# A change to a kernel

A Trainium2 kernel in raw Bass. Each change is traced through the code before it is run; then its result is given, and at the end why.

## The inputs

From the reference program:

~~~python
D_MODEL = 1024
BATCH = 1
SEQ = 4096
DEPTH = 1
CHUNK = 64
HEAD_DIM = 64
A_HEADS = 8
A_LEFT_CHUNKS = 8
A_BAND = (A_LEFT_CHUNKS + 1) * CHUNK
REL_CLIP = 128
B_HEADS = 8
B_KV_HEADS = 2
WINDOW = 128
B_LEFT_CHUNKS = WINDOW // CHUNK - 1
ROPE_THETA = 500000.0
ROT_DIM = HEAD_DIM // 4
D_A = A_HEADS * HEAD_DIM
D_B = B_HEADS * HEAD_DIM
D_BKV = B_KV_HEADS * HEAD_DIM
D_MIX = D_A + D_B
IN_SPLITS = (D_A, D_A, D_A, D_A, D_B, D_BKV, D_BKV, D_B)
D_IN = sum(IN_SPLITS)
PLE_DIM = 256
DN_ALPHA = (2 * DEPTH) ** 0.25
DN_BETA = (8 * DEPTH) ** -0.25
LN_EPS = 1e-5
kernel_name = "hybrid_chunked_relbias_swa_sink_deepnorm"
_drawn_inputs = setup_inputs
def setup_inputs(seed: int = 0) -> dict:
    key = jax.random.key(seed)
    ks = jax.random.split(key, 12)
    f32 = jnp.float32
    x = jax.random.normal(ks[0], (BATCH, SEQ, D_MODEL), f32)
    p = jax.random.normal(ks[1], (DEPTH, BATCH, SEQ, PLE_DIM), f32)
    positions = jnp.broadcast_to(jnp.arange(SEQ, dtype=jnp.int32)[None, :], (BATCH, SEQ))
    col_scales = (1.0, 1.0, DN_BETA, 1.0, 1.0, 1.0, DN_BETA, 1.0)
    col_scale = jnp.concatenate([jnp.full((n,), sc, f32) for n, sc in zip(IN_SPLITS, col_scales)])
    w_in = jax.random.normal(ks[2], (DEPTH, D_MODEL, D_IN), f32) * (D_MODEL ** -0.5) * col_scale
    rel_bias = jax.random.normal(ks[3], (DEPTH, A_HEADS, 2 * REL_CLIP + 1), f32) * 0.1
    sinks = jax.random.normal(ks[4], (DEPTH, B_HEADS), f32) * 0.5
    w_out = jax.random.normal(ks[5], (DEPTH, D_MIX, D_MODEL), f32) * (D_MIX ** -0.5) * DN_BETA
    ln_g = 1.0 + 0.02 * jax.random.normal(ks[6], (DEPTH, D_MODEL), f32)
    ln_b = 0.02 * jax.random.normal(ks[7], (DEPTH, D_MODEL), f32)
    w_ple_proj = jax.random.normal(ks[8], (DEPTH, PLE_DIM, D_MODEL), f32) * (PLE_DIM ** -0.5)
    w_ple_gate = jax.random.normal(ks[9], (DEPTH, D_MODEL, D_MODEL), f32) * (D_MODEL ** -0.5)
    return {"x": x, "p": p, "positions": positions, "w_in": w_in, "rel_bias": rel_bias,
            "sinks": sinks, "w_out": w_out, "ln_g": ln_g, "ln_b": ln_b,
            "w_ple_proj": w_ple_proj, "w_ple_gate": w_ple_gate}
def setup_inputs(seed=0):
    import zlib
    import numpy as np
    out = dict(_drawn_inputs(seed))
    spreads = {}
    factors = {'rel_bias': 22.336, 'sinks': 31.967, 'w_out': 2.887, 'ln_g': 7.508, 'ln_b': 7.858}
    for name, (base, spread) in spreads.items():
        noise = np.random.default_rng([zlib.crc32(name.encode()), seed]).standard_normal(out[name].shape)
        drawn = base * np.exp(spread * noise) if base else spread * noise
        out[name] = __import__('jax').numpy.asarray(drawn.astype(out[name].dtype))
    for name, factor in factors.items():
        out[name] = (out[name] * factor).astype(out[name].dtype)
    return out
~~~

## The kernel

This version passes the check below. Parts that the changes do not touch are left out, as marked.

~~~python
import numpy as np
import concourse.bass as bass
from concourse import mybir
from contextlib import ExitStack
D_MODEL, SEQ, CHUNK, HEAD = 1024, 4096, 64, 64
A_HEADS, A_LEFT, REL_CLIP = 8, 8, 128
B_HEADS, B_KV = 8, 2
THETA, ROT = 500000.0, 16
PLE = 256
LN_EPS = 1e-5
ALPHA = 2.0 ** 0.25
SCALE = HEAD ** -0.5
MASKED = -1e30
P = 128
# ... lines 15 to 18 left out
COL_BK, COL_V = 2560, 2688
# ... lines 20 to 24 left out
PAIRS = (("qk", 0), ("qk", 256), ("qk", 512), ("bq", 2048), ("qk", 768), ("g", 1024), ("g", 1280), ("bq", 2304), ("g", 1536),
         ("g", 1792))
BK = len(PAIRS)
# ... lines 28 to 36 left out
NBW = BAND * P
# ... lines 38 to 42 left out
PT_SLOTS = 4
# ... lines 44 to 46 left out
B_HALF = SEQ // 2
B_UNITS = B_HALF // (4 * CHUNK)
B_ALL = B_HEADS * B_UNITS
B_DOUBLES = B_ALL // 2
B_DRAIN = 9
B_RECIP0 = 6 * B_UNITS + 3
B_RECIP1 = 8 * B_UNITS + 7
# ... lines 54 to 85 left out
def mixes_at(g, s):
    found = []
    for a in range(1, BK):
        for op, at in enumerate((place(g, a, 2) - 7, place(g, a, 2) - 6, place(g, a, 2) - 6, place(g, a, 5) - 7)):
# ... lines 90 to 115 left out
def outs_at(a, i):
    return [(b, o) for b in (a - 1, a) if b >= 0 for o, at in enumerate(out_slots(b)) if at == (a, i)]
def turns_at(a, i):
    return [(b, o) for b in (a - 1, a) if b >= 0 for o, at in enumerate(turn_slots(b)) if at == (a, i)]
# ... lines 120 to 125 left out
def b_unit(u):
    kv, half, i = u // (4 * B_UNITS), u // (2 * B_UNITS) % 2, u // 2 % B_UNITS
    return 2 * kv + u % 2, half, i
def b_column(u):
    pair, s, i = b_unit(u)
    return s * P + pair * B_HALF // CHUNK + 4 * i
# ... lines 132 to 136 left out
def build(nc, x_blocks, x, pT, pos, w_blocks, w_values, rel_rev, sinks, w_out, w_gate, w_ple, ln_g, ln_b, rope_const, out):
# ... lines 138 to 140 left out
    with ctx:
        def sem(name):
            return ctx.enter_context(nc.semaphore(name))
# ... lines 144 to 155 left out
        psum = ctx.enter_context(nc.psum_tensor("psum", [P, 8, 512], f32))
        ident = ctx.enter_context(nc.sbuf_tensor("ident", [P, P], f32))
        sink_sb = ctx.enter_context(nc.sbuf_tensor("sink_sb", [P, 2, 4], f32))
        small = ctx.enter_context(nc.sbuf_tensor("small", [P, 64], f32))
        credit = ctx.enter_context(nc.sbuf_tensor("credit", [P, 8], f32))
        a_sum = ctx.enter_context(nc.sbuf_tensor("a_sum", [P, 2, NT], f32))
# ... lines 162 to 164 left out
        def sb(name, shape, dt=f32):
            return stage.enter_context(nc.sbuf_tensor(name, shape, dt))
        KH = KT // 2
# ... lines 168 to 181 left out
        xs_lo_b = sb("xs_lo_b", [P, 3, KH, TB], f32r)
        wop_hi, wop_lo = (sb(n, [P, W_RING, KH, P], f32r) for n in ("wop_hi", "wop_lo"))
        w_raw = sb("w_raw", [P, 7, KH, P])
        snap = sb("snap", [P, 7, TB])
        stage_out = sb("stage_out", [P, OUT_SLOTS, 2, TB])
        swap = sb("swap", [P, 2, TB])
        trig = sb("trig", [P, 2, 2, TB])
        rope_c = sb("rope_c", [P, 2])
        work = trig[:, 0, :, :]
        bias_row = trig[0:A_HEADS, 1, 0, 0:384]
        stage.close()
        x_hi = {"X11": xs_hi_a[:, 0], "X21": xs_hi_a[:, 1], "T1": xs_hi_b[:, 0], "X22": xs_hi_b[:, 1],
                "T2": xt_hi[:, 0], "T3": xt_hi[:, 1], "T4": xt_hi[:, 2]}
        x_lo = {"X11": xs_lo_a[:, 0], "X21": xs_lo_b[:, 0], "T1": xs_lo_b[:, 1], "X22": xs_lo_b[:, 2],
                "T2": xt_lo[:, 0], "T3": xt_lo[:, 1], "T4": xt_lo[:, 2]}
        first_raw = {"X11": x_raw_a[:, 0], "X12": x_raw_a[:, 1], "X21": x_raw_b[:, 0], "X22": x_raw_b[:, 1],
                     "T3": x_raw_a[:, 1], "T2": x_raw_a[:, 0], "T4": x_raw_b[:, 0], "T1": x_raw_a[:, 0]}
        next_raw = {"X11": x_raw_a[:, 0], "X12": x_raw_a[:, 1], "X21": x_raw_b[:, 0], "X22": x_raw_b[:, 1],
                    "T3": x_raw_a[:, 1], "T2": x_raw_a[:, 1], "T4": x_raw_b[:, 0], "T1": x_raw_a[:, 0]}
        def x_raw(g, name):
            return (next_raw if g else first_raw)[name]
        X_OF = ("X11", "X21", "T2", "T1", "T3", "X22", "T4")
        def a22(a):
            return x_raw_b[:, 1, 0, :].rearrange("p (k m) -> p k m", m=P) if a in (2, 4, 6, 8) else w_raw[:, 6, :, :]
        def v_raw(k):
            return v_raw_a[:, k, :] if k < 6 else v_raw_b[:, k - 6, :]
        aq_hi, aq_lo = (sb(n, [P, 2, SEQ], f32r) for n in ("aq_hi", "aq_lo"))
        ak = sb("ak", [P, 2, SEQ], f32r)
        av = sb("av", [P, 2, NT, P], f32r)
        prob = sb("prob", [P, RING, NBW])
        pt_hi = sb("pt_hi", [P, PT_SLOTS, BAND + 1, 2 * P], f32r)
        sb("bias_above", [P, 2560])
        bias = sb("bias", [P, 2, NBW])
        pt_lo = sb("pt_lo", [P, PT_SLOTS, BAND + 1, 2 * P], f32r)
        y_a = sb("y_a", [P, QSLOTS, TB])
        recip_t = sb("recip_t", [P, 2, P])
        a_recip = sb("a_recip", [P, A_HEADS * NT])
        stage.close()
        bq = sb("bq", [P, 2, 2 * B_HALF], f32r)
        bk_hi = sb("bk_hi", [P, 2, CHUNK + B_HALF], f32r)
        strip_a = sb("strip_a", [P, 3, D_MODEL])
        sb("strip_a_end", [P, 896])
        bk_lo = sb("bk_lo", [P, 2, CHUNK + B_HALF], f32r)
        strip_b = sb("strip_b", [P, 3, D_MODEL])
# ... lines 226 to 231 stand in the diff
        recipb_t = sb("recipb_t", [P, 2, P])
        stage.close()
        wo_hi, wo_lo = (sb(n, [P, KT, D_MODEL], f32r) for n in ("wo_hi", "wo_lo"))
        wg_hi, wg_lo = (sb(n, [P, KT, D_MODEL], f32r) for n in ("wg_hi", "wg_lo"))
        wp_hi = sb("wp_hi", [P, 2, D_MODEL], f32r)
        wp_raw = under("wp_raw", [P, 2, D_MODEL])
        wp_lo = sb("wp_lo", [P, 2, D_MODEL], f32r)
        below = ExitStack()
        strip_c = below.enter_context(nc.sbuf_tensor("strip_c", [P, 5, D_MODEL], f32))
        below.close()
        hT_hi, hT_lo = (sb(n, [P, KT, P], f32r) for n in ("hT_hi", "hT_lo"))
        sg = sb("sg", [P, D_MODEL])
        lng, lnb = (sb(n, [P, D_MODEL]) for n in ("lng", "lnb"))
        p_raw = sb("p_raw", [P, 2, 2, P])
        p_hi, p_lo = (sb(n, [P, 2, 2, P], f32r) for n in ("p_hi", "p_lo"))
        sb("b_end", [P, 256])
        y_two = sb("y_two", [P, 2, KT, P])
        y_raw = sb("y_raw", [P, 2, KT, P])
        g_c = sb("g_c", [P, 2, KT, P])
        r_c = sb("r_c", [P, KT, P])
        y_hi, y_lo = (sb(n, [P, KT, P], f32r) for n in ("y_hi", "y_lo"))
        h = [sb(f"h{i}", [P, D_MODEL]) for i in range(3)]
        stage.close()
        def strip(n):
            slot = STRIP_SLOT[n]
            if slot < 3:
                return strip_a[:, slot, :]
            if slot < 6:
                return strip_b[:, slot - 3, :]
            if slot < 11:
                return strip_c[:, slot - 6, :]
            if slot < 13:
                return h[slot - 10][:, :]
            return wp_raw[:, slot - 13, :]
        def strip_uses(n):
            return STRIP_SLOT[:n + 1].count(STRIP_SLOT[n])
        setup = sem("setup")
        ident_ready = sem("ident_ready")
        consts_loaded, rel_loaded = sem("consts_loaded"), sem("rel_loaded")
        setup_stored = sem("setup_stored")
        setup_step = sem("setup_step")
        bias_stored = sem("bias_stored")
        p_over = sem("p_over")
        x_loaded = {n: sem(f"x_loaded_{n}") for n in ("X11", "X12", "X21", "X22")}
        x_hi_done, x_split = sem("x_hi_done"), sem("x_split")
        x_mixed = sem("x_mixed")
        w_loaded = [sem(f"w_loaded{i}") for i in range(4)]
        w_mixed, w_hi_done, w_split = sem("w_mixed"), sem("w_hi_done"), sem("w_split")
        v_loaded, v_hi_done, v_split = sem("v_loaded"), sem("v_hi_done"), sem("v_split")
        prod_done, snap_done, sum_done = sem("prod_done"), sem("snap_done"), sem("sum_done")
        unit_act, unit_done = sem("unit_act"), sem("unit_done")
        unit_stored = [sem(f"unit_stored{i}") for i in range(OUT_SLOTS)]
        rope_step, rope_done = sem("rope_step"), sem("rope_done")
        trig_loaded = sem("trig_loaded")
        first_loaded = [sem(f"first_loaded{i}") for i in range(PARTS)]
        job_loaded = [sem(f"job_loaded{i}") for i in range(2)]
        scores_done, scores_used = sem("scores_done"), sem("scores_used")
        exp_done, recip_ready = sem("exp_done"), sem("recip_ready")
        probsT_done, probsT_hi, probsT_split = sem("probsT_done"), sem("probsT_hi"), sem("probsT_split")
        values_done, y_copied = sem("values_done"), sem("y_copied")
        y_stored = [sem(f"y_stored{i}") for i in range(QSLOTS)]
        recipT_done, recipT_copied, recip_stored = sem("recipT_done"), sem("recipT_copied"), sem("recip_stored")
        bq_loaded = [sem(f"bq_loaded{i}") for i in range(JB)]
# ... lines 295 to 301 stand in the diff
        by_half_copied = sem("by_half_copied")
        by_stored = [sem(f"by_stored{i}") for i in range(4)]
        cw_loaded = [sem(f"cw_loaded{i}") for i in range(STRIPS)]
        cw_hi_done, cw_split = sem("cw_hi_done"), sem("cw_split")
        ln_loaded = sem("ln_loaded")
        y_two_loaded, y_loaded, g_loaded, p_loaded = ([sem(f"{n}_loaded{i}") for i in range(2)]
                                                      for n in ("y_two", "y", "g", "p"))
        r_loaded = sem("r_loaded")
        y_joined, g_scaled, y_ready = sem("y_joined"), sem("g_scaled"), sem("y_ready")
        xn_loaded = [sem(f"xn_loaded{i}") for i in range(3)]
        y_hi_done, y_split = sem("y_hi_done"), sem("y_split")
        p_hi_done, p_split = sem("p_hi_done"), sem("p_split")
        mix_done, h_done = sem("mix_done"), sem("h_done")
        hT_done, hT_hi_done, hT_split = sem("hT_done"), sem("hT_hi_done"), sem("hT_split")
        ple_done, gate_done, sig_done = sem("ple_done"), sem("gate_done"), sem("sig_done")
        ple_gated, h2_done = sem("ple_gated"), sem("h2_done")
        ln_step, normalized, scaled = sem("ln_step"), sem("normalized"), sem("scaled")
        shifted = sem("shifted")
        last_scaled, last_shifted = sem("last_scaled"), sem("last_shifted")
        inverse_done, root_done = sem("inverse_done"), sem("root_done")
        out_stored = [sem(f"out_stored{i}") for i in range(3)]
        def x_ready(eng, g, name, h):
            if name in x_loaded:
                eng.wait_ge(x_loaded[name], 16 * (g + 1))
            else:
                order = ("T3", "T2", "T4", "T1") if g == 0 else ("T3", "T2", "T1", "T4")
                eng.wait_ge(x_mixed, 8 * g + 2 * order.index(name) + h + 1)
        def x_combine(dve, g, name, h):
            kh = slice(2 * h, 2 * h + 2)
            if name == "T3":
                for n in ("X12", "X22"):
                    dve.wait_ge(x_loaded[n], 16 * (g + 1))
                a, b, op = "X22", "X12", ALU.subtract
            elif name == "T2":
                dve.wait_ge(x_split, x_at(g, "X11" if g == 0 else "T3") + h + 1)
                x_ready(dve, g, "X11", h)
                x_ready(dve, g, "T3", h)
                a, b, op = "T3", "X11", ALU.add
            elif name == "T1":
                dve.wait_ge(x_split, x_at(g, "T2" if g == 0 else "X11") + h + 1)
                x_ready(dve, g, "T4" if g == 0 else "T2", h)
                a, b, op = "X22", "T2", ALU.subtract
# ... lines 344 to 392 left out
        def _(sp):
# ... lines 394 to 402 left out
            def load_w(g, a, b):
# ... lines 404 to 417 left out
                col = COL_BK if a == BK else PAIRS[a][1]
                sp.dma_start(w_raw[:, i, :, :], w_blocks[col // P + (b >= 2), b % 2]).then_inc(w_loaded[b], 16)
# ... lines 420 to 433 left out
            def store_pair(g, a, o):
                u = unit(g, "q", a, o)
                kind, col = PAIRS[a]
                ci, tj = OUT_AT[o]
                row, tok = col + ci * P, g * GT + tj * TB
# ... lines 439 to 463 left out
            def load_bias(head, s, done):
                for r0, n in ((0, 192), (64, 256)):
                    sp.dma_start(bias[r0:r0 + 64, s, NBW - 256:NBW - 256 + n],
# ... lines 467 to 542 left out
            def load_bq(group, block, which):
                pair, s, _ = b_unit(2 * B_UNITS * group)
# ... lines 545 to 646 left out
            GROUP = 2 * B_UNITS
            strip_steps = [step for step in range(5 * B_ALL // 8, B_ALL) if step % 4 in (1, 2)][:KT]
            for step in range(B_ALL + B_DRAIN):
# ... lines 650 to 657 left out
                if group in (1, 2) and since == 8:
                    sp.wait_ge(bvalues_done, B_UNITS * group)
# ... lines 660 to 666 left out
                if step == 3 * GROUP + 9:
                    for stored in by_stored:
                        sp.wait_ge(stored, 16 * (3 * B_UNITS // 4))
# ... lines 670 to 678 left out
            sp.wait_ge(bvalues_done, B_DOUBLES)
            for n in range(KT + 3, KT + 7):
                load_strip(n)
            for stored in by_stored:
                sp.wait_ge(stored, 16 * (B_DOUBLES // 4))
# ... lines 684 to 733 left out
        def _(pool):
# ... lines 735 to 739 left out
            for g in range(SEQ // TB):
                pool.dma_start(work[ROT * g:ROT * g + ROT, 0, :].bitcast(i32),
                               bass.AP(tensor=pos.tensor, offset=TB * g, ap=[[0, ROT], [1, TB]])
                               ).then_inc(consts_loaded, 16)
            for hd in range(2):
                pool.dma_start(sink_sb[64 * hd:64 * hd + 64, 0, :],
                               bass.AP(tensor=sinks.tensor, offset=4 * hd, ap=[[0, 64], [1, 4]]),
                               ).then_inc(consts_loaded, 16)
            pool.wait_ge(setup, 3)
            for g in range(8):
                for c in range(2):
                    pool.dma_start(trig_d[c, :, TB * g:TB * g + TB], swap[16 * g:16 * g + 16, c, :]
                                   ).then_inc(setup_stored, 16)
            pool.dma_start(bias_d[:, 0:384], bias_row[:, :]).then_inc(setup_stored, 16)
            pool.wait_ge(setup_stored, 16 * 17)
            for half in range(2):
                pool.dma_start(bias_q_d.rearrange("(h q) c -> h q c", q=P)[:, half * 64:half * 64 + 64, :],
                               bass.AP(tensor=bias_d.tensor, offset=127 - 64 * half, ap=[[384, A_HEADS], [-1, 64], [1, 256]])
                               ).then_inc(bias_stored, 16)
            def store_yb(d):
                pair, s, i = b_unit(2 * d)
                t0 = s * B_HALF + 4 * i * CHUNK
                pool.wait_ge(by_copied, d + 1)
                pool.wait_ge(by_half_copied, d + 1)
                pool.dma_start(yb_d[pair * P:pair * P + 4 * HEAD, t0:t0 + 4 * CHUNK].rearrange("(h d) t -> d h t", d=HEAD),
                             y_b[y_rows(d), d % 2, :, :]).then_inc(by_stored[d % 4], 16)
            def y_tile(t, s, first=False):
                two = y_two[:, s, :, :].rearrange("p (k c) t -> p k c t", c=2)
                pool.wait_ge(y_two_loaded[s], 8 * (t - s) + 16)
                if not first:
                    pool.wait_ge(y_split, t - 1)
                pool.tensor_tensor(y_raw[:, s, 0:KT // 2, :], two[:, :, 0, :], two[:, :, 1, :], ALU.add).then_inc(y_joined, 1)
                pool.wait_ge(g_loaded[s], 8 * (t - s) + 16)
                pool.wait_ge(r_loaded, 32 * t + 32)
                pool.tensor_tensor(g_c[:, s, :, :], g_c[:, s, :, :], r_c[:, :, :], ALU.mult).then_inc(g_scaled, 1)
                pool.wait_ge(y_joined, t + 1)
                pool.wait_ge(g_scaled, t + 1)
                pool.wait_ge(y_loaded[s], 8 * (t - s) + 16)
                pool.tensor_tensor(y_raw[:, s, :, :], y_raw[:, s, :, :], g_c[:, s, :, :], ALU.mult
                                   ).then_inc(y_ready, 1)
            def scale_shift(t, slot):
                pool.wait_ge(normalized, t + 1)
# ... lines 782 to 788 stand in the diff
                    y_tile(0, 0, True)
            pool.wait_ge(cw_split, KT)
            y_tile(1, 1, True)
            pool.wait_ge(ln_loaded, 32)
            with pool.Fori(0, 5) as it:
                for i in range(6):
                    y_tile(6 * it + i + 2, i % 2)
                    scale_shift(6 * it + i, i % 3)
            scale_shift(30, 0)
        @block.scalar
        def _(act):
            act.sem_inc(sig_done, 1)
            def w_hi(n):
                g, a, i = ring_at(n)
                if i in (0, 1):
                    act.wait_ge(w_loaded[i], 16 * (11 * g + a + 1))
                elif i == 6:
                    act.wait_ge(w_loaded[3], 16 * (BK * g + a + 1))
                else:
                    act.wait_ge(w_mixed, 4 * (BK * g + a) + {2: 3, 3: 2, 4: 1, 5: 4}[i])
                if n >= W_RING:
                    act.wait_ge(prod_done, ring_read(n - W_RING) + 1)
                act.activation(wop_hi[:, n % W_RING, :, :], a22(a) if i == 6 else w_raw[:, i, :, :], ACT.Copy).then_inc(w_hi_done, 1)
            def x_block_hi(g, name):
                if g > 0:
                    act.wait_ge(prod_done, (prod(g - 1, "v", 3, 5) if name in ("T2", "T3", "T4") else
                                            prod(g - 1, "k", ("X11", "X21", "T1", "X22").index(name))) + 1)
                for h in range(2):
                    x_ready(act, g, name, h)
                    act.activation(x_hi[name][:, 2 * h:2 * h + 2, :], x_raw(g, name)[:, 2 * h:2 * h + 2, :], ACT.Copy
                                   ).then_inc(x_hi_done, 1)
            def v_weights_hi(g, k):
                act.wait_ge(v_loaded, 16 * KT * (g + 1))
                act.wait_ge(prod_done, prod(g, "q", BK - 1, 2 if k < 3 else 4 if k < 6 else 6) + 1)
                act.activation(vw_hi[:, k, :], v_raw(k), ACT.Copy).then_inc(v_hi_done, 1)
            def snapshot(g, a, j):
                act.wait_ge(prod_done, prod(g, "q", a, 3 * j) + 1)
                if j == 0:
                    snap_free(act, g, "q", a)
                elif a == 1 and g > 0:
                    act.wait_ge(unit_done, unit(g - 1, "k", 1) + 1)
                act.activation(snap[:, 4 * (a % 2) + 2 * j, :], psum[:, bank_of(g, place(g, a, 3 * j)), :], ACT.Copy).then_inc(snap_done, 1)
# ... lines 831 to 866 left out
            for g in range(GROUPS):
                for s, (a, i) in enumerate(product_order(g)):
# ... lines 869 to 885 left out
                    if g == 0 and a == 2 and i == 2:
                        act.wait_ge(setup, 1)
                        act.activation(swap[:, 1, :], work[:, 1, :], ACT.Sin)
                        act.activation(swap[:, 0, :], work[:, 1, :], ACT.Sin, scale=0.5).then_inc(setup, 1)
# ... lines 890 to 908 left out
            def a_step(it, i):
# ... lines 910 to 920 left out
                if unit:
# ... lines 922 to 926 left out
                    act.activation(prob[:, r, NBW - n * P:NBW], prob[:, r, NBW - n * P:NBW], ACT.Exp,
                                   bias=a_low(r), scale=-1.0, accum_out=a_sum[:, s, t:t + 1]).then_inc(exp_done, 1)
                unit = a_unit(it, i, 2)
                if unit:
                    u, s, t = unit
                    n, e = min(BAND, t + 1), t % 2
                    act.wait_ge(probsT_done, u + 1)
                    src = psum[:, 2 + 2 * e:4 + 2 * e, :].rearrange("p a b -> p (a b)")[:, 0:n * P]
                    act.activation(pt_hi[:, (t // 2) % PT_SLOTS, e + BAND - n:e + BAND, e * P:e * P + P],
                                   src.rearrange("p (j q) -> p j q", q=P), ACT.Copy).then_inc(probsT_hi, 1)
            for i in range(A_TURN):
                a_step(0, i)
            for it in range(1, A_HEADS // 2):
                for i in range(A_TURN):
                    a_step(it, i)
            for i in range(A_TURN, A_TURN + A_DRAIN):
                a_step(A_HEADS // 2 - 1, i)
            act.wait_ge(recipT_done, 1)
            act.activation(recip_t[:, :, :].rearrange("p b q -> p (b q)"), psum[:, 0, 0:2 * P], ACT.Copy
                           ).then_inc(recipT_copied, 1)
            def y_tile_hi(t, s, first=False):
                act.wait_ge(y_ready, t + 1)
                if not first:
                    act.wait_ge(mix_done, t)
                act.activation(y_hi[:, :, :], y_raw[:, s, :, :], ACT.Copy).then_inc(y_hi_done, 1)
            def b_sinks(s):
                act.wait_ge(bexp_done, (3 + s) * 2 * B_UNITS)
                for pair in range(B_HEADS // 2):
                    cols = slice(s * P + pair * 32, s * P + pair * 32 + 32)
                    last = act.activation(b_shift[:, cols], b_shift[:, cols], ACT.Exp, bias=sink_sb[:, 0, pair:pair + 1],
                                          scale=1.0)
                last.then_inc(bsink_done, 1)
            def b_recip_copy(s):
                act.wait_ge(brecipT_done, s + 1)
                act.activation(recipb_t[:, s, :], psum[:, 3, 0:P], ACT.Copy).then_inc(brecipT_copied, 1)
            def b_step(step):
                if step == B_RECIP0:
                    b_recip_copy(0)
                u = step - 1
                if 0 <= u < B_ALL:
                    act.wait_ge(bshift_ready, u + 1)
                    pair, s, i = b_unit(u)
# ... lines 969 to 979 stand in the diff
                    act.wait_ge(bprobsT_done, u + 1)
                    act.activation(ptb_hi[:, u // 2 % 3, :, u % 2, :], psum[:, 2 + u % 2, :].rearrange("p (c q) -> p c q", q=P),
                                   ACT.Copy).then_inc(bprobsT_hi, 1)
                if step % 2 == 0 and 0 <= step - 8 and (step - 8) // 2 < B_DOUBLES:
                    d = (step - 8) // 2
                    act.wait_ge(bvalues_done, d + 1)
                    if d >= 4:
                        act.wait_ge(by_stored[d % 4], 16 * (d // 4))
                    act.activation(y_b[y_rows(d), d % 2, :, 0:2 * CHUNK].rearrange("p h (c q) -> p h c q", q=CHUNK),
                                   psum[0:HEAD, 4 + 2 * (d % 2), :].rearrange("p (c h q) -> p h c q", h=4, q=CHUNK),
                                   ACT.Copy).then_inc(by_half_copied, 1)
                if step in (B_RECIP0 - 2, B_RECIP1 - 2):
                    b_sinks(step == B_RECIP1 - 2)
            strips = ([(wo_hi, k) for k in range(KT)] + [(wg_hi, k) for k in range(KT)] + [(wp_hi, k) for k in range(2)])
            def strip_hi(n):
                dst, k = strips[n]
                act.wait_ge(cw_loaded[STRIP_SLOT[n]], 16 * strip_uses(n))
                if n == KT:
                    act.wait_ge(bvalues_done, B_DOUBLES)
                if n == KT + 4:
                    act.wait_ge(cw_split, KT + 3)
                act.activation(dst[:, k, :], strip(n), ACT.Copy).then_inc(cw_hi_done, 1)
            for step in range(B_ALL + B_DRAIN):
                b_step(step)
                if B_ALL <= step < B_ALL + KT:
                    strip_hi(step - B_ALL)
                if step == B_ALL + 3:
                    y_tile_hi(0, 0, True)
            def p_tile_hi(t, s, first=False):
                act.wait_ge(p_loaded[s], 8 * (t - s) + 16)
                if not first:
                    act.wait_ge(ple_done, t - 1)
                act.activation(p_hi[:, s, :, :], p_raw[:, s, :, :], ACT.Copy).then_inc(p_hi_done, 1)
            def hT_tile_hi(t):
                act.wait_ge(hT_done, t + 1)
                act.activation(hT_hi[:, :, :].rearrange("p k t -> p (k t)"),
                               psum[:, 2:4, :].rearrange("p a b -> p (a b)"), ACT.Copy).then_inc(hT_hi_done, 1)
            def sigmoid(t):
                act.wait_ge(gate_done, t + 1)
                act.wait_ge(h2_done, t + 1)
                act.activation(sg[:, :], psum[:, 4:6, :].rearrange("p a b -> p (a b)"), ACT.Sigmoid).then_inc(sig_done, 1)
            def root(t):
# ... lines 1022 to 1047 left out
        def _(dve):
# ... lines 1049 to 1051 left out
            def mix_weights(g, a, op):
# ... lines 1053 to 1058 left out
                elif op == 1:
                    dve.wait_ge(w_loaded[3], 16 * (n + 1))
                    dst, x0, x1, how = a21, a21, a22(a), ALU.add
# ... lines 1062 to 1087 left out
            def combine(g, a, name):
# ... lines 1089 to 1120 left out
                dve.tensor_tensor(dst, x0, x1, ALU.add).then_inc(sum_done, 1)
            def turn(rope, j, row):
# ... lines 1123 to 1132 left out
                dve.tensor_tensor(row, swap[:, 0, :], swap[:, 1, :], ALU.add).then_inc(rope_done, 1)
# ... lines 1134 to 1154 left out
            def value_add(g, m, o):
# ... lines 1156 to 1158 left out
                dve.tensor_tensor(part if o < 2 else s1, s1, part, ALU.add).then_inc(sum_done, 1)
# ... lines 1160 to 1175 left out
            def tables(n):
                if n == 0:
# ... lines 1178 to 1181 left out
                    chain(dve.tensor_scalar(bias_row[:, :], bias_row[:, :], small[0:A_HEADS, 0:1], 1.0 / SCALE,
# ... lines 1183 to 1186 left out
                if n == 1:
                    ROUND = 12582912.0
                    chain(dve.tensor_scalar(kk, ang, 1.0 / (2 * np.pi), None, ALU.mult))
                    chain(dve.tensor_scalar(kk, kk, ROUND, None, ALU.add))
# ... lines 1191 to 1199 left out
                if n == 3:
                    dve.wait_ge(setup, 2)
                    chain(dve.tensor_tensor(swap[:, 0, :], swap[:, 0, :], swap[:, 0, :], ALU.mult))
                    chain(dve.tensor_scalar(swap[:, 0, :], swap[:, 0, :], -2.0, 1.0, ALU.mult, ALU.add))
# ... lines 1204 to 1223 left out
            for g in range(GROUPS):
                for s, (a, i) in enumerate(product_order(g)):
# ... lines 1226 to 1255 left out
                for m in range(4):
# ... lines 1257 to 1268 left out
                    if m == 1 and g + 1 == GROUPS:
                        for s in range(2):
                            dve.memset(bias[:, s, 0:NBW - 256], 0.0).then_inc(ln_step, 1)
                            dve.memset(bias[0:64, s, NBW - 64:NBW], MASKED).then_inc(ln_step, 1)
                        dve.wait_ge(ln_step, step[0] + 4)
                        for s in range(2):
                            dve.memset(bias[64:128, s, 0:64], MASKED).then_inc(ln_step, 1)
# ... lines 1276 to 1285 left out
                for j in range(2):
                    dve.wait_ge(prod_done, prod(g, "k", 1 + 2 * j) + 1)
                    dve.tensor_tensor(snap[:, 5 + j, :], snap[:, 4, :], psum[:, bank_of(g, 87 + j), :], ALU.add).then_inc(sum_done, 1)
# ... lines 1289 to 1295 left out
                    for part in range(2):
                        x_combine(dve, g + 1, "T4", part)
            CHAINED = step[0]
            def a_step(it, i):
                unit = a_unit(it, i, 0)
                if unit:
                    u, s, t = unit
                    n, r = min(BAND, t + 1), t % RING
                    if t == 0:
                        wait_head(dve, it, s, t)
                    dve.wait_ge(scores_done, u + 1)
                    dve.memset(credit[:, 7:8], 0.0)
                    dve.tensor_tensor_reduce(
                        out=prob[:, r, NBW - n * P:NBW].rearrange("p (a b) -> p a b", a=2),
                        in0=psum[:, 0:2, 0:n * P // 2],
                        in1=bias[:, s, NBW - n * P:NBW].rearrange("p (a b) -> p a b", a=2),
                        scale=-SCALE, scalar=3e38, op0=ALU.add, op1=ALU.min,
                        accum_out=a_low(r)).then_inc(scores_used, 1)
                unit = a_unit(it, i, 3)
                if unit:
                    u, s, t = unit
                    n, e = min(BAND, t + 1), t % 2
                    dve.wait_ge(probsT_hi, u + 1)
                    if isinstance(it, int) and it == 0 and u == 6:
                        dve.wait_ge(p_over, 1)
                    at = (slice(None), (t // 2) % PT_SLOTS, slice(e + BAND - n, e + BAND), slice(e * P, e * P + P))
                    src = psum[:, 2 + 2 * e:4 + 2 * e, :].rearrange("p a b -> p (a b)")[:, 0:n * P]
                    dve.tensor_tensor(pt_lo[at], src.rearrange("p (j q) -> p j q", q=P), pt_hi[at].bitcast(f32),
                                      ALU.subtract).then_inc(probsT_split, 1)
                    if t == NT - 1:
                        dve.wait_ge(exp_done, u + 1)
                        dve.reciprocal(a_recip[:, bass.ds((2 * it + s if i - 3 >= 0 else 2 * it - 1) * NT, NT)],
                                       a_sum[:, s, :]).then_inc(recip_ready, 1)
            for i in range(A_TURN):
                a_step(0, i)
            for it in range(1, A_HEADS // 2):
                for i in range(A_TURN):
                    a_step(it, i)
            for i in range(A_TURN, A_TURN + A_DRAIN):
                a_step(A_HEADS // 2 - 1, i)
            dve.memset(bk_hi[:, 0, 0:CHUNK].bitcast(f32), 0.0).then_inc(bpad_zero, 1)
            dve.memset(bk_lo[:, 0, 0:CHUNK].bitcast(f32), 0.0).then_inc(bpad_zero, 1)
# ... lines 1338 to 1344 stand in the diff
                dve.reciprocal(half, half).then_inc(brecip_ready, 1)
            def b_step(step):
                u = step - 4
                if 0 <= u < B_ALL:
                    dve.wait_ge(bprobsT_hi, u + 1)
                    at = (slice(None), u // 2 % 3, slice(None), u % 2, slice(None))
                    dve.tensor_tensor(ptb_lo[at], psum[:, 2 + u % 2, :].rearrange("p (c q) -> p c q", q=P),
                                      ptb_hi[at].bitcast(f32), ALU.subtract).then_inc(bprobsT_split, 1)
                u = step
                if u < B_ALL:
                    pair, s, i = b_unit(u)
                    dve.wait_ge(bscores_done, u + 1)
                    sc = psum[:, u % 2, :].rearrange("p (c k) -> p c k", k=P)
                    mx = small[:, 4 * (u % 4):4 * (u % 4) + 4]
# ... lines 1359 to 1364 stand in the diff
                    else:
                        dve.tensor_reduce(out=mx, in_=sc, op=ALU.max, axis=AX.X).then_inc(bmax_done, 1)
                if step % 2 == 0 and 0 <= step - 8 and (step - 8) // 2 < B_DOUBLES:
                    d = (step - 8) // 2
                    dve.wait_ge(bvalues_done, d + 1)
                    if d >= 4:
                        dve.wait_ge(by_stored[d % 4], 16 * (d // 4))
                    dve.tensor_copy(y_b[y_rows(d), d % 2, :, 2 * CHUNK:4 * CHUNK].rearrange("p h (c q) -> p h c q", q=CHUNK),
                                    psum[0:HEAD, 5 + 2 * (d % 2), :].rearrange("p (c h q) -> p h c q", h=4, q=CHUNK)
                                    ).then_inc(by_copied, 1)
                u = step
                if u < B_ALL:
                    col = b_column(u)
                    dve.wait_ge(bmax_done, u + 1)
                    dve.tensor_scalar(b_shift[:, col:col + 4], small[:, 4 * (u % 4):4 * (u % 4) + 4],
                                      -SCALE, sink_sb[:, 1, pair:pair + 1], ALU.mult, ALU.min).then_inc(bshift_ready, 1)
                if step in (B_RECIP0 - 1, B_RECIP1 - 1):
                    b_recip(step == B_RECIP1 - 1)
            strips = ([(wo_hi, wo_lo, k) for k in range(KT)] + [(wg_hi, wg_lo, k) for k in range(KT)]
                      + [(wp_hi, wp_lo, k) for k in range(2)])
            def strip_lo(n):
                hi, lo, k = strips[n]
                dve.wait_ge(cw_hi_done, n + 1)
                if n >= 3:
                    dve.wait_ge(cw_split, n - 2)
                dve.tensor_tensor(lo[:, k, :], strip(n), hi[:, k, :].bitcast(f32),
                                  ALU.subtract).then_inc(cw_split, 1)
            def y_tile_lo(t, s):
                dve.wait_ge(y_hi_done, t + 1)
                dve.tensor_tensor(y_lo[:, :, :], y_raw[:, s, :, :], y_hi[:, :, :].bitcast(f32), ALU.subtract
                                  ).then_inc(y_split, 1)
            for step in range(B_ALL + B_DRAIN):
                b_step(step)
                if B_ALL <= step < B_ALL + KT:
                    strip_lo(step - B_ALL)
                if step == B_ALL + 3:
                    y_tile_lo(0, 0)
            LN0 = CHAINED + 6
            LN_STEPS = 8
            def p_tile_lo(t, s):
                dve.wait_ge(p_hi_done, t + 1)
                dve.tensor_tensor(p_lo[:, s, :, :], p_raw[:, s, :, :], p_hi[:, s, :, :].bitcast(f32),
                                  ALU.subtract).then_inc(p_split, 1)
            def residual(t, slot, turn):
                dve.wait_ge(xn_loaded[slot], 16 * turn + 16)
                dve.wait_ge(mix_done, t + 1)
                dve.scalar_tensor_tensor(h[slot][:, :], h[slot][:, :], ALPHA32,
                                         psum[:, 0:2, :].rearrange("p a b -> p (a b)"), ALU.mult, ALU.add
# ... lines 1413 to 1419 left out
            def layer_norm(t, slot):
# ... lines 1421 to 1426 left out
                dve.tensor_tensor(hs, hs, sg[:, :], ALU.add).then_inc(h2_done, 1)
# ... lines 1428 to 1435 left out
                dve.tensor_scalar(var, var, LN_EPS, None, ALU.add).then_inc(ln_step, 1)
# ... lines 1437 to 1443 left out
                dve.tensor_scalar(tmp, tmp, -0.5, 1.5, ALU.mult, ALU.add).then_inc(ln_step, 1)
# ... lines 1445 to 1475 left out
            dve.tensor_tensor(h[1][:, :], h[1][:, :], lnb[:, :], ALU.add).then_inc(last_shifted, 1)
        @block.tensor
        def _(pe):
            def mm(dst, lhs, rhs, start, stop):
                return pe.matmul(dst, lhs, rhs, start=start, stop=stop)
            def feature_product(bank, n, name, start=True, stop=True):
                for k in range(KH):
# ... lines 1483 to 1486 left out
                    last = mm(psum[:, bank, :], wl, xh, False, stop and k == KH - 1)
                last.then_inc(prod_done, 1)
            def token_product(bank, m, w, names):
                for j, (name, k0) in enumerate(names):
                    for k in range(KH):
# ... lines 1492 to 1496 left out
                        last = mm(dst, xl, wh, False, j == len(names) - 1 and k == KH - 1)
                last.then_inc(prod_done, 1)
            for g in range(GROUPS):
                for s, (a, i) in enumerate(product_order(g)):
# ... lines 1501 to 1528 left out
            def a_scores(u, s, t):
# ... lines 1530 to 1533 left out
                for q in (aq_hi, aq_lo):
                    for a in range(2):
                        last = mm(psum[:, a, 0:w], q[:, s, t * P:t * P + P], ak[:, s, k0 + a * w:k0 + a * w + w],
                                  q is aq_hi, q is aq_lo)
                last.then_inc(scores_done, 1)
            def a_transpose(u, t):
# ... lines 1540 to 1543 left out
                for j in range(n):
                    b = 2 + 2 * e + j // 4
                    last = pe.transpose(psum[:, b, (j % 4) * P:(j % 4) * P + P],
                                        prob[:, t % RING, NBW - (n - j) * P:NBW - (n - j - 1) * P], ident[:, :])
                last.then_inc(probsT_done, 1)
            def a_values(u, it, quad, s, pr, part):
                first_tile = 2 * pr - (BAND - 1)
                order = [i for i in (1, 2, 0, 3, 4, 5) if first_tile + i >= 0]
                half = (len(order) + 1) // 2
# ... lines 1553 to 1557 left out
                for m in range(0, half) if part == 0 else range(half, len(order)):
# ... lines 1559 to 1561 left out
                    for pt in (pt_hi, pt_lo):
                        last = mm(bank[:, at + c0:at + c1], av[:, s, first_tile + i, :], pt[:, pr % PT_SLOTS, i, c0:c1],
                                  m == 0 and pt is pt_hi, m == len(order) - 1 and pt is pt_lo)
                if part == 1 and pr % 2 == 1:
                    last.then_inc(values_done, 1)
# ... lines 1567 to 1596 left out
            for b in range(2):
                last = pe.transpose(psum[:, 0, b * P:b * P + P], a_recip[:, b * P:b * P + P], ident[:, :])
            last.then_inc(recipT_done, 1)
            def b_scores(u):
                pair, s, i = b_unit(u)
                if u % 4 == 0:
                    pe.wait_ge(bq_loaded[i // 2], 32 * (u // (2 * B_UNITS) + 1))
                if i == 0:
                    pe.wait_ge(bk_loaded[s], 32 * (pair // 2 + 1))
                if u >= 2:
                    pe.wait_ge(bexp_done, u - 1)
                for c in range(4):
                    t = (4 * i + c) * CHUNK
                    for bk in (bk_hi, bk_lo):
                        last = mm(psum[:, u % 2, c * P:c * P + P], bq[:, u % 2, 2 * t:2 * t + P], bk[:, s, t:t + P],
                                  bk is bk_hi, bk is bk_lo)
                last.then_inc(bscores_done, 1)
            def b_transpose(u):
                pe.wait_ge(bexp_done, u + 1)
                if u >= 2:
                    pe.wait_ge(bprobsT_split, u - 1)
                for c in range(4):
                    last = pe.transpose(psum[:, 2 + u % 2, c * P:c * P + P], prob_b[:, u % 4, c, :], ident[:, :])
                last.then_inc(bprobsT_done, 1)
            def b_values(d, part):
# ... lines 1622 to 1629 left out
                for c in range(2 * part, 2 * part + 2):
# ... lines 1631 to 1635 left out
                    last = mm(dst, vl, ph, False, True)
                if part == 1:
                    last.then_inc(bvalues_done, 1)
            def b_recip_transpose(s, units):
                pe.wait_ge(brecip_ready, s + 1)
                pe.wait_ge(bprobsT_split, units)
                pe.transpose(psum[:, 3, 0:P], b_sum[:, s * P:s * P + P], ident[:, :]).then_inc(brecipT_done, 1)
# ... lines 1643 to 1656 left out
            def product(bank, l_hi, l_lo, r_hi, r_lo, kts, split0=None):
                for n in range(2):
                    cols = slice(n * 512, n * 512 + 512)
                    dst = psum[:, bank + n, :]
                    for k in range(kts):
# ... lines 1662 to 1665 left out
                        last = mm(dst, l_lo[:, k, :], r_hi[:, k, cols], False, k == kts - 1)
                return last
# ... lines 1668 to 1680 left out
            def transpose_h(t, slot):
                pe.wait_ge(h_done, t + 1)
                for k in range(KT):
                    last = pe.transpose(psum[:, 2 + k // 4, (k % 4) * P:(k % 4) * P + P], h[slot][:, k * P:k * P + P],
                                        ident[:, :])
                last.then_inc(hT_done, 1)
# ... lines 1687 to 1704 left out
def _rope_const():
    half = ROT // 2
    inv = np.float32(THETA) ** (-np.arange(half, dtype=np.float32) / np.float32(half))
    c = np.zeros((P, 2), np.float32)
    r = np.arange(P) % ROT
    c[:, 0] = inv[r % half]
    c[:, 1] = np.where(r < half, -1.0, 1.0)
# ... lines 1712 to 1743 left out
~~~

## The check

Each version is built for the chip and then run in the instruction-level simulator with its race detector on. The run must end, and the outputs must be finite and agree with the reference within bounds. A version can fail by a data race, a semaphore race, a deadlock, NaN or inf, wrong values, a read of memory that it has not written, or a refusal by the build. The simulator fills memory that was never written with NaN and refuses most reads of bytes that still belong to an earlier tile.

## Change 1, to the kernel above

~~~diff
--- before.py
+++ after.py
@@ -226,6 +226,7 @@
         sb("strip_b_end", [P, 896])
         v_b = sb("v_b", [P, 2, B_HALF // CHUNK, P], f32r)
         prob_b = sb("prob_b", [P, 4, 4, P])
+        b_fold = sb("b_fold", [P, 8, 64])
         ptb_hi, ptb_lo = (sb(n, [P, 3, 4, 2, P], f32r) for n in ("ptb_hi", "ptb_lo"))
         y_b = sb("y_b", [P, 2, 4, 4 * CHUNK])
         b_shift, b_sum = (sb(n, [P, 2 * P]) for n in ("b_shift", "b_sum"))
@@ -295,7 +296,7 @@
         bk_loaded, bv_loaded = ([sem(f"{n}_loaded{i}") for i in range(2)] for n in ("bk", "bv"))
         bscores_done, bmax_done, bshift_ready = sem("bscores_done"), sem("bmax_done"), sem("bshift_ready")
         bexp_done, bpad_zero = sem("bexp_done"), sem("bpad_zero")
-        bsink_done, bsum_done, brecip_ready = sem("bsink_done"), sem("bsum_done"), sem("brecip_ready")
+        brow_read, brow_folded, brow_summed, bsink_done, bsum_done, brecip_ready = sem("brow_read"), sem("brow_folded"), sem("brow_summed"), sem("bsink_done"), sem("bsum_done"), sem("brecip_ready")
         brecipT_done, brecipT_copied, brecip_stored = sem("brecipT_done"), sem("brecipT_copied"), sem("brecip_stored")
         bprobsT_done, bprobsT_hi, bprobsT_split = sem("bprobsT_done"), sem("bprobsT_hi"), sem("bprobsT_split")
         bvalues_done, by_copied = sem("bvalues_done"), sem("by_copied")
@@ -782,7 +783,28 @@
                 pool.tensor_tensor(h[slot][:, :], h[slot][:, :], lng[:, :], ALU.mult).then_inc(scaled, 1)
                 pool.wait_ge(scaled, t + 1)
                 pool.tensor_tensor(h[slot][:, :], h[slot][:, :], lnb[:, :], ALU.add).then_inc(shifted, 1)
+            def row_sums(d):
+                pool.wait_ge(bexp_done, 2 * d + 2)
+                if d > 0:
+                    pool.wait_ge(brow_summed, 2 * d)
+                two = prob_b[:, 2 * (d % 2):2 * (d % 2) + 2, :, :].rearrange("p u c k -> p (u c) k")
+                fold = b_fold[:, :, :]
+                pool.tensor_tensor(fold, two[:, :, 0:64], two[:, :, 64:128], ALU.add).then_inc(brow_read, 1)
+                pool.wait_ge(brow_read, d + 1)
+                for n, half in enumerate((32, 16, 8, 4, 2)):
+                    pool.tensor_tensor(fold[:, :, 0:half], fold[:, :, 0:half], fold[:, :, half:2 * half], ALU.add
+                                       ).then_inc(brow_folded, 1)
+                    pool.wait_ge(brow_folded, 5 * d + n + 1)
+                for u in range(2):
+                    col = b_column(2 * d + u)
+                    last = pool.tensor_tensor(b_sum[:, col:col + 4], b_fold[:, 4 * u:4 * u + 4, 0], b_fold[:, 4 * u:4 * u + 4, 1],
+                                              ALU.add)
+                last.then_inc(brow_summed, 2)
+            for d in range(3):
+                row_sums(d)
             for d in range(B_DOUBLES):
+                if d + 3 < B_DOUBLES:
+                    row_sums(d + 3)
                 store_yb(d)
                 if d == B_DOUBLES - 4:
                     pool.wait_ge(bshift_ready, B_ALL)
@@ -969,11 +991,11 @@
                     q, col = u % 4, b_column(u)
                     if u >= 4:
                         act.wait_ge(bprobsT_done, u - 3)
+                        act.wait_ge(brow_read, (u - 4) // 2 + 1)
                     for c in range(4):
                         lo = CHUNK if s == 0 and i == 0 and c == 0 else 0
                         last = act.activation(prob_b[:, q, c, lo:P], psum[:, u % 2, c * P + lo:c * P + P], ACT.Exp,
-                                              bias=b_shift[:, col + c:col + c + 1], scale=SCALE,
-                                              accum_out=b_sum[:, col + c:col + c + 1])
+                                              bias=b_shift[:, col + c:col + c + 1], scale=SCALE)
                     last.then_inc(bexp_done, 1)
                 u = step - 3
                 if 0 <= u < B_ALL:
@@ -1338,7 +1360,7 @@
             dve.memset(v_b[0:CHUNK, 0, 0, :].bitcast(f32), 0.0).then_inc(bpad_zero, 1)
             def b_recip(s):
                 dve.wait_ge(bsink_done, s + 1)
-                dve.wait_ge(bexp_done, (3 + s) * 2 * B_UNITS)
+                dve.wait_ge(brow_summed, (3 + s) * 2 * B_UNITS)
                 half = b_sum[:, s * P:s * P + P]
                 dve.tensor_tensor(half, half, b_shift[:, s * P:s * P + P], ALU.add).then_inc(bsum_done, 1)
                 dve.wait_ge(bsum_done, s + 1)
@@ -1359,6 +1381,7 @@
                     if s == 0 and i == 0:
                         if u >= 4:
                             dve.wait_ge(bprobsT_done, u - 3)
+                            dve.wait_ge(brow_read, (u - 4) // 2 + 1)
                         dve.memset(prob_b[:, u % 4, 0, 0:CHUNK], 0.0)
                         dve.tensor_reduce(out=mx[:, 0:1], in_=sc[:, 0, CHUNK:P], op=ALU.max, axis=AX.X)
                         dve.tensor_reduce(out=mx[:, 1:4], in_=sc[:, 1:4, :], op=ALU.max, axis=AX.X).then_inc(bmax_done, 1)
~~~

### Trace

1. The diff, in order.
- `b_fold` `[P, 8, 64]` f32 is added between `prob_b` and `ptb_hi` in the second stage: 2048 B per partition, moving every later buffer of that stage.
- Three semaphores are added: `brow_read`, `brow_folded`, `brow_summed`.
- Pool gains `row_sums(d)`: it reads `prob_b`, works in `b_fold` and writes `b_sum`; three calls run ahead, then `row_sums(d + 3)` runs before `store_yb(d)`.
- ACT's exponential loses `accum_out` into `b_sum` and gains a wait on `brow_read`.
- DVE's `b_recip` waits on `brow_summed` instead of `bexp_done`.
- DVE's memset of `prob_b` gains a wait on `brow_read`.

2. Constants: `B_HALF` = 2048, `B_UNITS` = 8, `B_ALL` = 64, `B_DOUBLES` = 32, `B_RECIP0` = 51, `B_RECIP1` = 71. Steps run 0 to 72.

3. Operands of `row_sums`. Everything is in SBUF, so the Trainium skill's rule that GpSimd cannot touch PSUM is met. `two` is `[P, 8, 128]`; its halves are `[P, 8, 64]`, matching `fold`. The folds go 64→32→16→8→4→2, five `brow_folded` increments, with waits at 5d+1 to 5d+5. The last adds take elements 0 and 1 into four columns. Shapes agree.

4. Does ACT overwrite `prob_b` too early? Unit u uses slot u % 4. At u = 4 ACT waits `brow_read` ≥ 1, at u = 5 also 1, at u = 6 it waits 2, at u = 63 it waits 30. Double (u-4)//2 is the last user of that slot, and its first add carries the increment. The DVE memset for s == 0, i == 0 (u = 16, 17, 32, 33) has the same wait. Closed.

5. Masked columns. For s = 0, i = 0, c = 0 ACT writes columns 64 to 127 only; DVE has zeroed columns 0 to 63, and `bexp_done` comes after `bshift_ready`, which follows the memset on DVE. The row sum reads written bytes, and the zeros add nothing. Closed.

6. Does Pool deadlock? `row_sums(d + 3)` needs `bexp_done` 2d+8, which is the exponential of u = 2d+7 at ACT step 2d+8. That exponential needs `brow_read` ≥ d+2, given by `row_sums(d + 1)` in Pool trip d-2. At d = 28 `row_sums(31)` needs unit 63, at ACT step 64, while `store_yb(27)` before it needs the copies at step 62. `b_recip(0)` at DVE step 50 needs `brow_summed` 48, from `row_sums(23)` in trip 20, after `store_yb(19)`, whose copies are at step 46. `b_recip(1)` at step 70 needs 64, from trip 28. No cycle appears.

7. Space and aliasing: who else owns the bytes after the shift? The stages are closed and reused, so second-stage and third-stage buffers share addresses. Offsets from the stage base, second stage:
- `bq` 0 to 32768; `bk_hi` 16896 B to 49664; `strip_a` to 61952; pad to 65536.
- `bk_lo` to 82432; `strip_b` to 94720; pad to 98304; `v_b` to 131072; `prob_b` to 139264.
- Before: `ptb_hi` to 151552, `ptb_lo` to 163840, `y_b` to 172032, `b_shift` to 173056, `b_sum` to 174080, `recipb_t` to 175104.
- After: `b_fold` to 141312, `ptb_lo` ends at 165888, `y_b` at 174080, `b_shift` is 174080 to 175104, `b_sum` 175104 to 176128, `recipb_t` 176128 to 177152.

8. Third stage: `wo_*` and `wg_*` 4 × 32768 = 131072; `wp_hi` to 139264; `wp_lo` to 147456 (`wp_raw` comes from `under`, whose definition is left out; the name and the sum below fit an overlay). `hT_hi`, `hT_lo` to 155648; `sg` to 159744; `lng`, `lnb` to 167936; `p_raw` to 169984; `p_hi`, `p_lo` to 174080; `b_end` 1024 B to 175104. Thus `b_end` ends exactly where the old second stage ended, and `y_two` starts at 175104, slot 0 covering 175104 to 179200. The pad is sized so that `y_two` and what follows lie clear of the second stage.

9. With the shift, `b_sum` covers `y_two[:, 0, 0:2, :]` and `recipb_t` covers `y_two[:, 0, 2:4, :]`. Is `y_two` slot 0 live while `b_sum` is? Pool runs `y_tile(0, 0, True)` at d == 28, inside the loop. It waits `y_two_loaded[0]` ≥ 16 and reads `two`. `row_sums(31)` runs just before it in the same trip. DVE's `y_tile_lo(0, 0)` runs at step 67, yet `b_recip(1)` reads and rewrites `b_sum[:, 128:256]` only at step 70. So the tile 0 load has to complete while `b_sum` still holds the second half's sums.

10. Could some order save it? The SP lines that issue the `y_two` load are left out. If the load lands before the last row sums, they overwrite data that `y_tile(0, 0)` then reads; if after, it destroys sums that `b_recip(1)` needs. For a race, is the load ordered against Pool's writes to `b_sum`? The load precedes `y_tile` by `y_two_loaded`, but no printed wait in `row_sums` looks at `y_two_loaded`, so Pool's `b_sum` writes do not wait for the load. In the other direction, a wait on `brow_summed` appears only in `row_sums` and `b_recip`; the diff adds none on SP. The printed SP wait at step 57 is `by_stored` for 24 doubles, which puts only `row_sums` up to 26 before it; doubles 27 to 31 stay unordered with a load issued around there. The Trainium skill states that DMA is ordered only by its completion semaphore.

11. Other moved buffers. `y_b` now reaches 174080, over `p_raw`, `p_hi` and `p_lo`; SP waits all `by_stored` counts before left-out lines. `b_fold` lies under `wp_lo`; the strip order is partly left out. These do not change the finding.

12. Forecast. The semaphore handshakes for the sums hold. The 2048 B move `b_sum` and `recipb_t` beyond the 1024 B `b_end` into `y_two`, whose slot 0 is loaded while the sums are live. Corruption follows on any schedule; the first thing met should be the DMA write into `y_two` against Pool's unordered writes to `b_sum`, a data race. On a chip, wrong values would be next.

Verdict before the run: it fails with a data race (chance of passing: 4 in 100).

### Result

The version failed with a data race.

~~~text
RaceCondition: Single-core race (core 0)
WRITE(y_two) without proper synchronization with prior op WRITE(b_sum) which is Pool instruction #275, but this WRITE is only synchronized with Pool instructions through #274. The current op is SDMA packets on HWDGE queue of SP (qSPDynamicHW) engines 0,1,2,3,4,5,6,7,8,9,10,11,12,13,14,15 (#760 on engine 0).
Prior Instruction I-2620 :  PL TensorTensor wait:S[brow_folded]>=135 out=[dt.float32@b_sum_set+200:[[256, 128], [1, 4]]] in=[dt.float32@b_fold_set:[[512, 128], [64, 4]], dt.float32@b_fold_set+1:[[512, 128], [64, 4]]] op=AluOpType.add 
Current Instruction I-1634 :  SP DMACopy wait:S[brecip_stored]>=64 out=[dt.float32@y_two_set:[[2048, 128], [128, 8], [1, 128]]] in=[dt.float32@ya_d_set:[[4096, 128], [524288, 8], [1, 128]]] queue=qSPDynamicHW mode=Copy oob_is_err=True cce_op=AluOpType.bypass single_packet=False ant_dge_precooked=True  update:S[y_two_loaded0]+=16
~~~

## Trying a fix

Steps 9 to 12 found it: the SP load I-1634 into `y_two` overlaps `b_sum`, written by Pool I-2620. Its `brow_folded` wait of 135 is 5 × 26 + 5, double 26. `b_fold` needs 2048 B that move nothing; the 3584 B pad `strip_a_end` supplies them.

~~~diff
--- before.py
+++ after.py
@@ -221,5 +221,6 @@
         bk_hi = sb("bk_hi", [P, 2, CHUNK + B_HALF], f32r)
         strip_a = sb("strip_a", [P, 3, D_MODEL])
-        sb("strip_a_end", [P, 896])
+        b_fold = sb("b_fold", [P, 8, 64])
+        sb("strip_a_end", [P, 384])
         bk_lo = sb("bk_lo", [P, 2, CHUNK + B_HALF], f32r)
         strip_b = sb("strip_b", [P, 3, D_MODEL])
@@ -227,5 +228,4 @@
         v_b = sb("v_b", [P, 2, B_HALF // CHUNK, P], f32r)
         prob_b = sb("prob_b", [P, 4, 4, P])
-        b_fold = sb("b_fold", [P, 8, 64])
         ptb_hi, ptb_lo = (sb(n, [P, 3, 4, 2, P], f32r) for n in ("ptb_hi", "ptb_lo"))
         y_b = sb("y_b", [P, 2, 4, 4 * CHUNK])
~~~

512 + 384 = 896 floats, so every other buffer returns to its old address and `b_sum` ends below `y_two`. The new risk is the pad's neighbours in time: `aq_lo` before it, read by PE before `bscores_done`, and `wo_lo[:, 7, :]` after it, written by DVE at step 71, after `b_recip(1)` waited for `brow_summed` 64 at step 70. Both are ordered. Left-out waits and a fault hidden by the early stop remain the small doubt. Chance of passing: 89 in 100.

The patched version passed the check.

The run confirms that the patched layout passes the whole check; it was not run on a chip. The patch cures the fault: `b_sum` lies below `y_two` again, no wait is added, and `row_sums` stays whole on Pool, so nothing of the change is given up.

## Why change 1 failed

The deciding rule is that buffers sharing bytes need disjoint lifetimes and an ordering between them; the overlap comes from the code, the missing order from the message. Before the change `b_sum` ended at 174080 and `recipb_t`, which lies under `b_end`, ended at 175104, where `y_two` starts. A chip would be harmed too (not run): `y_tile_lo(0, 0)` at step 67 depends on the load, while `b_recip(1)` reads `b_sum[:, 128:256]` only at step 70.

The trace in hindsight. The forecast was right. Steps 7 to 9 decided it: the byte totals put `b_sum` on `y_two` slot 0 while the sums are live.

Step 4 is false in "u = 16, 17, 32, 33": `b_unit(16)` gives s = 1, so the units with s = 0, i = 0 are 0, 1, 32 and 33, and the added wait runs only for 32 and 33.

Step 10 is false in "puts only `row_sums` up to 26 before it; doubles 27 to 31 stay unordered": the final adds of double 26 are unordered too, and the message names one of them. That they were issued before `store_yb(23)` does not make them finished.

Steps 1, 7 and 8 misnumber the stages: by the printed `stage.close()` lines, `bq` to `recipb_t` form the third stage and `wo_hi` to `h` the fourth. The offsets do not depend on it.

Step 10 rested on left-out SP lines for the load; the message settles that the load has no edge to that add. Step 8 assumed how `under` places `wp_raw`; the collision agrees with that total. Step 12's wrong values were never reached, and they share the overlap, which the patched version lacks.

To carry over. When a buffer is added in the middle of a stage whose addresses a later stage reuses, add up both layouts in bytes and check whether the moved tail enters a later buffer that can be written before the old data is finished with. Off TensorE, count a compute instruction as finished only if a wait or an explicit drain covers its completion, not because a later one on its queue was issued.
